# A change to a kernel

A Trainium2 kernel in raw Bass. Each change is traced through the code before it is run; then its result is given, and at the end why.

## The inputs

From the reference program:

~~~python
D_MODEL = 1024
BATCH = 1
SEQ = 1024
DEPTH = 1
BLOCK = 128
HEAD_DIM = 64
A_HEADS = 4
A_QK = 32
A_V = 2 * A_QK
B_QHEADS = 4
B_KVHEADS = 2
B_WINDOW = 128
C_PATTERNS = ((128, 1), (512, 4), (2048, 16))
C_HEADS = 4
D_HEADS = 4
D_TOPK_MAX = 256
IDX_HEADS = 8
IDX_DIM = 32
REL_BUCKETS = 32
REL_MAX_DIST = 2048
A_BIAS0 = 0
B_BIAS0 = A_BIAS0 + A_HEADS
C_BIAS0 = B_BIAS0 + B_QHEADS
D_BIAS0 = C_BIAS0 + len(C_PATTERNS) * C_HEADS
N_BIAS_HEADS = D_BIAS0 + D_HEADS
N_BRANCH = 4
BRANCH_WIDTH = 256
N_EXPERTS = 16
N_GROUPS = 4
EXPERTS_PER_GROUP = N_EXPERTS // N_GROUPS
TOP_K = 2
GROUP_SCORE_TOPK = 2
D_FF_EXPERT = 256
MOE_BLOCK = 128
DEEPNORM_ALPHA = (2 * DEPTH) ** 0.25
DEEPNORM_BETA = (8 * DEPTH) ** -0.25
IN_WIDTH = sum(w for _, w in IN_SPLITS)
kernel_name = 'hybrid_gated_four_mixer_deepnorm_moe'
_drawn_inputs = setup_inputs
def setup_inputs(seed: int = 0) -> dict:
    key = jax.random.key(seed)
    ks = jax.random.split(key, 21)
    L, D, E, F = DEPTH, D_MODEL, N_EXPERTS, D_FF_EXPERT
    def nrm(k, shape, s):
        return jax.random.normal(k, shape, jnp.float32) * s
    return {
        'x': nrm(ks[0], (BATCH, SEQ, D), 1.0),
        'c': nrm(ks[1], (BATCH, D), 1.0),
        'rel_table': nrm(ks[2], (REL_BUCKETS, N_BIAS_HEADS), 0.5),
        'w_router': nrm(ks[3], (D, E), D ** -0.5),
        'b_router': nrm(ks[4], (E,), 0.01),
        'w_ada': nrm(ks[5], (L, D, 6 * D), 0.1 * D ** -0.5),
        'b_ada': nrm(ks[6], (L, 6 * D), 0.01),
        'w_in': nrm(ks[7], (L, D, IN_WIDTH), D ** -0.5),
        'a_lambda_q': nrm(ks[8], (L, 2, A_QK), 0.1),
        'a_lambda_k': nrm(ks[9], (L, 2, A_QK), 0.1),
        'a_subln_g': 1.0 + nrm(ks[10], (L, A_V), 0.01),
        'b_sinks': nrm(ks[11], (L, B_QHEADS), 0.5),
        'w_branch': nrm(ks[12], (L, N_BRANCH, BRANCH_WIDTH, D), BRANCH_WIDTH ** -0.5),
        'w_out': nrm(ks[13], (L, D, D), DEEPNORM_BETA * D ** -0.5),
        'ln1_g': 1.0 + nrm(ks[14], (L, D), 0.01),
        'ln1_b': nrm(ks[15], (L, D), 0.01),
        'w_exp_gate': nrm(ks[16], (L, E, D, F), D ** -0.5),
        'w_exp_up': nrm(ks[17], (L, E, D, F), D ** -0.5),
        'w_exp_down': nrm(ks[18], (L, E, F, D), DEEPNORM_BETA * F ** -0.5),
        'ln2_g': 1.0 + nrm(ks[19], (L, D), 0.01),
        'ln2_b': nrm(ks[20], (L, D), 0.01),
    }
def setup_inputs(seed=0):
    import zlib
    import numpy as np
    out = dict(_drawn_inputs(seed))
    spreads = {}
    factors = {'a_subln_g': 7.229, 'b_sinks': 23.08, 'ln2_g': 32.247, 'ln2_b': 33.487}
    for name, (base, spread) in spreads.items():
        noise = np.random.default_rng([zlib.crc32(name.encode()), seed]).standard_normal(out[name].shape)
        drawn = base * np.exp(spread * noise) if base else spread * noise
        out[name] = __import__('jax').numpy.asarray(drawn.astype(out[name].dtype))
    for name, factor in factors.items():
        out[name] = (out[name] * factor).astype(out[name].dtype)
    return out
~~~

## The kernel

This version passes the check below. Parts that the changes do not touch are left out, as marked.

~~~python
import math
from contextlib import ExitStack
import numpy as np
import concourse.bass as bass
from concourse import mybir
F32 = mybir.dt.float32
ALU = mybir.AluOpType
ACT = mybir.ActivationFunctionType
AX = mybir.AxisListType
P = 128
D = 1024
S = 1024
KT = D // P
NT = S // P
HALF = 512
# ... lines 16 to 22 left out
TOPK = 256
# ... lines 24 to 29 left out
COL = {}
# ... lines 31 to 33 left out
TABLES = (("A", 0, 1024, 1023, 1, 1023), ("B", 4, 256, 255, 1, 127), ("C0", 8, 256, 255, 1, 128),
# ... lines 35 to 39 left out
TAB_W = _o
def table_constants():
    onehot = np.zeros((32, TAB_W), np.float32)
# ... lines 43 to 55 left out
    blockones = np.zeros((P, P), np.float32)
    blockones[:64, :64] = blockones[64:, 64:] = 1.0 / 64
    tri = np.where(np.arange(P)[None, :] <= np.arange(P)[:, None], 0.0, MASKED).astype(np.float32)
    iota = np.broadcast_to(np.arange(16, dtype=np.float32) - 99.0, (P, 16)).copy()
    p = np.arange(P, dtype=np.float32)
    return dict(before=(p[:, None] < p[None, :]).astype(np.float32), ones=np.ones((P, P), np.float32),
                iota_row=np.broadcast_to(p, (P, P)).copy(),
                token_id=(p[:, None] + P * np.arange(NT, dtype=np.float32)[None, :]), onehot=onehot, tabmask=mask, headsel=sel.reshape(4, 256), blockones=blockones,
                ident=np.eye(P, dtype=np.float32), causal=tri, iota=iota)
N_TAB = sum(-(-(x[2] + P) // HALF) for x in TABLES)
def build(nc, t, out, scratch):
    ctx = ExitStack()
    with ctx:
        def sb(name, shape, dt=F32):
            return ctx.enter_context(nc.sbuf_tensor(name, shape, dt))
        def sem(name):
            return ctx.enter_context(nc.semaphore(name))
        KB = 256
        uT_ = sb("uT", [P, KT, S])
        oT_ = sb("oT", [P, 4, 2, S])
        ring_ = sb("ring", [P, 2, KT * HALF])
        qkv_ = sb("qkv", [P, 32 * KB])
        strips_ = sb("strips", [P, 30 * KB])
        SR = sb("SR", [P, 4, S])
        PT = sb("PT", [P, 2, S])
        isel = sb("isel", [P, 4224])
        ident = sb("ident_sb", [P, P])
        causal = sb("causal_sb", [P, P])
        bones = sb("bones_sb", [P, P])
        hsel = sb("hsel_sb", [4, 2, P])
        iota = sb("iota_sb", [P, 16])
        badaT = sb("badaT", [P, 48])
        modT = sb("modT", [P, 48])
        cT = sb("cT", [P, 2, KT])
# ... lines 90 to 95 stand in the diff
        iw = sb("iw", [P, NT, 8])
        mx = sb("mx", [P, 224 + 8])
        negm = sb("negm", [P, 224 + 8])
        den = sb("den", [P, 224 + 8])
        rec = sb("rec", [P, 224 + 8])
        top8 = sb("top8", [P, 8])
        stats = sb("stats", [P, 2, 2, 6])
        mv = sb("mv", [P, 2, 2])
        sd = sb("sd", [P, 2])
        slot_idx = sb("slot_idx", [P, NB], mybir.dt.int32)
        slot_now = sb("slot_now", [P, 2], mybir.dt.int32)
        block_expert = sb("block_expert", [P, NB], mybir.dt.int32)
        block_new = sb("block_new", [P, NB], mybir.dt.int32)
        block_slot = sb("block_slot", [P, NB], mybir.dt.int32)
        dest_idx = sb("dest_idx", [P, 2 * NT], mybir.dt.int32)
        uT, oT = uT_, oT_
        ring = [ring_[:, i, :].rearrange("p (k n) -> p k n", k=KT) for i in range(2)]
# ... lines 113 to 117 left out
        xn = qkv_[:, 0:8 * S].rearrange("p (t n) -> p t n", t=NT)
        mrg = xn
        yacc = xn
        x1 = oT_[:, :, :, :].rearrange("p a b s -> p (a b) s")
        vT = uT_
        stripAD = strips_[:, 0:4 * S].rearrange("p (h s) -> p h s", h=4)
        stripB = strips_[:, 4 * S:5 * S].rearrange("p (h s) -> p h s", h=4)
        stripC = [strips_[:, 5 * S:6 * S].rearrange("p (h s) -> p h s", h=4),
# ... lines 126 to 130 left out
        psT = ctx.enter_context(nc.psum_tensor("psT", [P, S], F32))
        XG, XT, YB = (qkv_[:, 2 * i * S:2 * (i + 1) * S].rearrange("p (r s) -> p r s", r=2) for i in range(3))
        SIG, HN, HT = (qkv_[:, 6 * S + i * HALF:6 * S + (i + 1) * HALF].rearrange("p (r s) -> p r s", r=2) for i in range(3))
        before, ones, iota_row = (SR[:, 3, i * P:(i + 1) * P] for i in range(3))
        token_id = SR[:, 3, 3 * P:3 * P + NT]
        onehots = SR[:, 0:2, :].rearrange("p r s -> p (r s)")
        block_hot = SR[:, 2, 0:2 * NT * NB].rearrange("p (c b) -> p c b", b=NB)
        route = strips_[:, 6 * S:6 * S + 11 * P].rearrange("p (r t e) -> p r t e", r=11, t=NT)
        small = strips_[:, 6 * S + 11 * P:6 * S + 12 * P]
# ... lines 140 to 146 stand in the diff
        lam_sum = sem("lam_sum")
        lam_exp = sem("lam_exp")
        mod_sum = sem("mod_sum")
        mod_ready = sem("mod_ready")
# ... lines 151 to 157 stand in the diff
        relu_taken = sem("relu_taken")
        relu_used = sem("relu_used")
        biased = sem("biased")
        probs_ready = sem("probs_ready")
        diff_ready = sem("diff_ready")
        pT_ready, pT_copied = sem("pT_ready"), sem("pT_copied")
# ... lines 164 to 197 left out
        dve_step, act_step = sem("dve_step"), sem("act_step")
# ... lines 199 to 204 left out
        PROJ = {}
        WITH_ADA = ("C0", "C1", "C2", "A")
# ... lines 207 to 221 left out
        BASE = {"B": 0, "C0": 32, "C1": 64, "C2": 96, "A": 128, "D": 192}
# ... lines 223 to 252 left out
        def tile_tokens(ap, name, j):
            if name == "C1":
                return ap.rearrange("p (a r) -> p r a", r=4)[:, j // 2, (j % 2) * P:(j % 2) * P + P]
            if name == "C2":
                return ap.rearrange("p (a r) -> p r a", r=8)[:, j, :]
            return ap[:, j * P:(j + 1) * P]
        def half_in_order(dst, src, name, hf):
            if name in ("C1", "C2"):
                r = 4 if name == "C1" else 8
# ... lines 262 to 265 left out
        def rows_to_tokens(dst, src, name, hf):
            if name in ("C1", "C2"):
                r = 4 if name == "C1" else 8
# ... lines 269 to 271 left out
        RAW = {"A": 0, "B": 1, "C0": 2, "C1": 0, "C2": 3, "D": 3}
        def stand(eng, n):
            eng.drain().then_inc(phase, 1)
            eng.wait_ge(phase, 5 * n)
        picks = qkv_[:, 0:4 * S].rearrange("p (r s) -> p r s", r=4)
        ytmp = SR[:, 0:2, :]
        yout = qkv_[:, 4 * S:6 * S].rearrange("p (r s) -> p r s", r=2)
        picked = strips_[:, 6 * S + 7 * P:6 * S + 8 * P]
        earlier = PT[:, 1, 0:(NT + 1) * NE]
        topw, rank, blk, moved = (PT[:, 1, 2 * P + 2 * NT * i:2 * P + 2 * NT * (i + 1)] for i in range(4))
        blk_sum = PT[:, 1, 3 * P:3 * P + NB]
# ... lines 283 to 296 stand in the diff
        def blocks(eng, step_of):
            step_of(0, 0, 0)
            step_of(1, 1, 1)
            step_of(2, 0, 2)
            step_of(3, 1, 3)
            with eng.Fori(2, NB // 2) as i:
# ... lines 303 to 310 stand in the diff
            src = scratch["shifted"][h, 0:P * (TAB_W + P)].rearrange("(p n) -> p n", p=P)[:, c0:c0 + width]
            eng.dma_start(dst, src).then_inc(s, 16)
# ... lines 313 to 350 stand in the diff
            sp.wait_ge(gcols_out, 32)
            for r, src in enumerate((scratch["gates"][0:1, :], t["ln1_g"], t["ln1_b"],
                                     scratch["gates"][1:2, :], t["ln2_g"], t["ln2_b"])):
                sp.dma_start(rows[:, r, :], src.broadcast_to([P, D])).then_inc(rows_in, 16)
            for d in range(KT):
                if d >= 2:
                    sp.wait_ge(wb_used, d - 1)
                for b in range(4):
                    c0 = COL["gate"] + b * D + d * P
                    sp.dma_start(ring[d % 2][:, :, b * P:(b + 1) * P],
                                 w[:, c0:c0 + P].rearrange("(k p) n -> p k n", p=P)).then_inc(wb_in[d % 2], 16)
                    sp.dma_start(PT[:, d % 2, b * 256:(b + 1) * 256].rearrange("p (k n) -> p k n", k=2),
                                 t["w_branch"][0, b, :, d * P:(d + 1) * P].rearrange("(k p) n -> p k n", p=P)
                                 ).then_inc(wb_in[d % 2], 16)
            stand(sp, 2)
            for dst, name in ((before, "before"), (ones, "ones"), (iota_row, "iota_row"), (token_id, "token_id")):
                sp.dma_start(dst, t[name]).then_inc(moe_const_in, 16)
            for hf in range(2):
                sp.dma_start(ring[hf], t["w_out"][0][:, hf * HALF:(hf + 1) * HALF]
                             .rearrange("(k p) n -> p k n", p=P)).then_inc(wo_in, 16)
            for j in range(NT):
                if j >= 2:
                    sp.wait_ge(x1_ready, j - 1)
                    sp.dma_start(scratch["x1"][(j - 2) * P:(j - 1) * P, :], x1[:, j - 2, :]).then_inc(x1_out, 16)
                sp.dma_start(SR[:, j % 2, :], t["x"][0, j * P:(j + 1) * P, :]).then_inc(xr_in[j % 2], 16)
            for j in (NT - 2, NT - 1):
                sp.wait_ge(x1_ready, j + 1)
                sp.dma_start(scratch["x1"][j * P:(j + 1) * P, :], x1[:, j, :]).then_inc(x1_out, 16)
            stand(sp, 3)
            sp.dma_start(PT[:, 0, 0:P].rearrange("p (k e) -> p k e", k=KT),
# ... lines 381 to 383 left out
            sp.wait_ge(slots_ready, 1)
            def load_weights(b, r, least):
# ... lines 386 to 389 left out
                if refill(b):
                    sp.wait_ge(gu_ready, b - 1)
# ... lines 392 to 395 left out
                if refill(b):
                    sp.wait_ge(down_ready, b - 1)
                sp.dma_start(down_all[:, bass.ds(slot, 1), :].rearrange("p a (k n) -> p (a k) n", k=2),
                             t["w_exp_down"][0, bass.ds(e, 1), :, :].rearrange("e (k p) n -> p (e k) n", p=P),
                             cond=new).then_inc(e_in[r], 16)
            blocks(sp, load_weights)
            for j in range(NT):
                sp.wait_ge(fin_ready, j + 1)
                sp.dma_start(out[0, j * P:(j + 1) * P, :], yout[:, j % 2, :]).then_inc(out_done[j % 2], 16)
            for o in out_done:
                sp.wait_ge(o, 16 * NT // 2)
        @block.tensor
        def _(pe):
            mm = nc.tensor.matmul
            n_out = 0
# ... lines 411 to 414 left out
            n_ada = 0
            last_pt = {0: 0, 1: 0}
            def landed(n):
                pe.wait_ge(w_landed[n % 2], 16 * sum(len(chunks[i]) for i in range(n % 2, n + 1, 2)))
            def bank():
                if n_out >= 2:
                    pe.wait_ge(out_taken, n_out - 1)
                return pb[n_out % 2]
            def norm_bank():
# ... lines 424 to 435 stand in the diff
                for c in range(0, width + P, HALF):
                    wd = min(HALF, width + P - c)
                    if n >= 2:
                        pe.wait_ge(tab_taken, n - 1)
                    at = TAB_OFF[name] + c
                    mm(psS[n % 2][0:4, 0:wd], PT[0:32, 0, h0:h0 + 4], onehot[:, at:at + wd],
                       start=True, stop=True).then_inc(tab_ready, 1)
# ... lines 443 to 453 stand in the diff
                    o = bank()
                    for q in range(4):
                        last = nc.tensor.transpose(o[:, q * P:(q + 1) * P], xn[:, 4 * hf + q, k * P:(k + 1) * P], ident[:])
                    last.then_inc(out_ready, 1)
                    n_out += 1
            pe.wait_ge(out_taken, n_out)
            def project_T(n, cols, with_ada=False):
                nonlocal n_out, n_ada
                for c in range(cols):
                    for hf in range(2):
                        o = bank()
                        for k in range(KT):
                            last = mm(o[:], ring[n % 2][:, k, c * P:(c + 1) * P], uT[:, k, hf * HALF:(hf + 1) * HALF],
# ... lines 467 to 482 stand in the diff
                    o = bank()
                    for k in range(KT):
                        last = mm(o[:, 0:cols], tile_tokens(uT[:, k, :], name, j), ring[n % 2][:, k, at:at + cols],
                                  start=(k == 0), stop=(k == KT - 1))
                    last.then_inc(out_ready, 1)
                    n_out += 1
            landed(4)
            project_T(4, 3)
            project_V(4, "I", 8, 384)
            pe.drain().then_inc(w_used, 1)
            pe.wait_ge(out_taken, n_out)
            for j in range(2, NT):
                for h in range(8):
# ... lines 496 to 498 left out
                    for c in range(0, (j + 1) * P, HALF):
                        wd = min(HALF, (j + 1) * P - c)
                        last = mm(psS[s % 2][:, c:c + wd], qT[r:r + 32, h // 4, j * P:(j + 1) * P],
# ... lines 502 to 505 left out
            for name in ORDER:
                n = PROJ[name]
                landed(n)
                project_T(n, 2 + KCOLS[name], name in WITH_ADA)
                pe.drain().then_inc(w_used, 1)
                landed(n + 1)
                project_V(n + 1, name, VCOLS[name])
                pe.drain().then_inc(w_used, 1)
                pe.wait_ge(out_taken, n_out)
# ... lines 515 to 549 left out
                def weigh_values(i):
# ... lines 551 to 553 left out
                    pe.wait_ge(pT_copied, BANKS[BASE[name] + (2 * i if name == "A" else i)])
# ... lines 555 to 559 left out
                    last.then_inc(out_ready, 1)
# ... lines 561 to 569 left out
                pe.wait_ge(out_taken, n_out)
                if name in ("B", "D"):
                    pe.wait_ge(cols_ready, 1 if name == "B" else 3)
                    for pr in range(2):
                        for hf in range(2):
                            o = norm_bank()
                            for q in range(4):
                                c0 = (4 * (4 * hf + q) + 2 * pr) * 64
# ... lines 578 to 580 left out
                if name == "C2":
                    for g in range(3):
                        for stat in (mx, den):
                            for hf in range(2):
                                o = norm_bank()
                                for q in range(4):
                                    c0 = BASE[f"C{g}"] + 4 * (4 * hf + q)
# ... lines 588 to 597 left out
                if name == "A":
                    for i in range(4):
                        pe.wait_ge(sq_ready, i + 1)
                        mm(norm_bank(), bones[:], bm[:, i % 2, 0:HALF], start=True, stop=True).then_inc(norm_ready, 1)
# ... lines 602 to 606 left out
            for d in range(KT):
# ... lines 608 to 624 left out
                pe.drain().then_inc(wb_used, 1)
            stand(pe, 2)
            pe.wait_ge(wo_in, 32)
            def to_vT(j):
                nonlocal n_out
                pe.wait_ge(x1_ready, j + 1)
                for hf in range(2):
# ... lines 632 to 635 left out
                    last.then_inc(out_ready, 1)
# ... lines 637 to 649 left out
            pe.wait_ge(out_taken, n_out)
# ... lines 651 to 661 left out
            mm(pb[0][:, P:P + NE], ones, earlier[:, P:P + NE], start=True, stop=True).then_inc(ranks, 1)
# ... lines 663 to 691 left out
            def down(b, r, slot):
# ... lines 693 to 695 left out
                for c in range(2):
                    for f in range(2):
                        last = mm(psS[r][:, c * HALF:(c + 1) * HALF], HT[:, r, f * P:(f + 1) * P],
# ... lines 699 to 713 left out
        def _(act):
            fn = nc.scalar.activation
            n_out = n_self = n_pt = n_vT = 0
            def take(dst, src, scale=1.0, bias=None):
                nonlocal n_out
                act.wait_ge(out_ready, n_out + 1)
                if bias is None:
                    ins = fn(dst, src, ACT.Copy, scale=scale)
                else:
                    ins = fn(dst, src, ACT.Identity, scale=scale, bias=bias)
                ins.then_inc(out_taken, 1)
# ... lines 725 to 750 stand in the diff
                    take(dst[:, hf * HALF:(hf + 1) * HALF], nxt()[:])
            for j in range(NT):
                take(iw[:, j, :], nxt()[:, 0:8])
            s = 0
            for j in range(2, NT):
                for h in range(8):
                    act.wait_ge(scores_ready, s + 1)
                    if s >= 4:
                        act.wait_ge(relu_used, s - 3)
                    fn(SR[:, s % 4, 0:(j + 1) * P], psS[s % 2][:, 0:(j + 1) * P], ACT.Relu).then_inc(relu_taken, 1)
                    s += 1
            for name in ORDER:
                scale = (32 if name == "A" else 64) ** -0.5
                for c in range(2 + KCOLS[name]):
# ... lines 765 to 773 stand in the diff
                def exps(i):
                    h, j, k0, k1 = todo[i]
                    n = (k1 - k0) * P
                    for m in range(2 if name == "A" else 1):
                        a = BASE[name] + (2 * i + m if name == "A" else i)
                        act.wait_ge(biased, a + 1)
                        fn(SR[:, a % 4, 0:n], SR[:, a % 4, 0:n], ACT.Exp, bias=negm[:, a:a + 1],
                           accum_out=den[:, a:a + 1]).then_inc(probs_ready, 1)
                def copy_probs(i):
                    nonlocal n_pt
                    h, j, k0, k1 = todo[i]
                    u = ORDER.index(name) * 32 + i
                    if u >= 2 and i < 2:
                        pass
                    elif i >= 2:
                        act.wait_ge(out_ready, n_out)
                    for b, c in enumerate(range(k0, k1, 4)):
                        wd = (min(c + 4, k1) - c) * P
                        act.wait_ge(pT_ready, n_pt + 1)
                        fn(PT[:, u % 2, b * HALF:b * HALF + wd], psT[:, b * HALF:b * HALF + wd], ACT.Copy).then_inc(pT_copied, 1)
                        n_pt += 1
                def take_output(i):
                    h, j, k0, k1 = todo[i]
                    dst = tile_tokens(oT[:, RAW[name], h // 2, :], name, j)
                    take(dst[(h % 2) * 64:(h % 2) * 64 + 64], nxt()[0:64, 0:P])
# ... lines 799 to 809 left out
                if name == "C2":
                    for g in range(3):
                        act.wait_ge(shift_ready, g + 1)
                        fn(fac[g], fac[g], ACT.Exp).then_inc(shift_exp, 1)
                if name == "A":
                    for i in range(4):
                        act.wait_ge(ms_ready, i + 1)
                        fn(bm[:, i % 2, 0:HALF], bm[:, i % 2, 0:HALF], ACT.Sqrt, bias=epsc[:]).then_inc(rms_ready, 1)
            act.wait_ge(mod_ready, 2)
            for r, c0 in ((0, 16), (1, 40)):
                act.dma_start(scratch["gates"][r].rearrange("(k p) -> p k", p=P), modT[:, c0:c0 + 8],
                              allow_slow_non_contiguous=True).then_inc(gcols_out, 16)
            stand(act, 1)
            for n in range(4 * KT):
# ... lines 824 to 826 left out
                fn(SR[:, n % 4, :], psS[n % 2][:], ACT.Sigmoid).then_inc(sig_ready, 1)
            stand(act, 2)
            def take_vT(j):
                nonlocal n_out
                for hf in range(2):
                    act.wait_ge(out_ready, n_out + 1)
# ... lines 833 to 838 left out
            for j in range(NT):
                act.wait_ge(var_ready, j + 1)
                fn(sd[:, 0:1], mv[:, 0, 1:2], ACT.Sqrt, bias=epsc[:]).then_inc(sd_ready, 1)
# ... lines 842 to 847 left out
            fn(route[:, 0], route[:, 0], ACT.Exp).then_inc(logit_exp, 1)
            def take_rows(b, r, least):
# ... lines 850 to 852 left out
                for k in range(KT):
                    ins = fn(XT[:, r, k * P:(k + 1) * P], psT[:, k * P:(k + 1) * P], ACT.Identity,
                             scale=modT[:, 32 + k:33 + k], bias=modT[:, 24 + k:25 + k])
                ins.then_inc(xt_taken, 1)
            def store_results(b, r):
                act.wait_ge(yb_ready, b + 1)
                act.dma_start(scratch["yb"][bass.ds(b * P, P), :] if not isinstance(b, int) else
                              scratch["yb"][b * P:(b + 1) * P, :], YB[:, r, :]).then_inc(yb_out[r], 16)
            def act_block(b, r, least):
# ... lines 862 to 866 left out
                fn(SIG[:, r, :], pb[r][:, 0:FF], ACT.Sigmoid).then_inc(gsig_ready, 1)
# ... lines 868 to 870 left out
                fn(HT[:, r, :], pb[r][:, 0:FF], ACT.Copy).then_inc(ht_taken, 1)
                if least >= 1:
                    store_results(b - 1, 1 - r)
            take_rows(0, 0, 0)
            blocks(act, act_block)
            store_results(NB - 1, 0)
            for j in range(NT):
                act.wait_ge(var_ready, NT + j + 1)
# ... lines 879 to 884 stand in the diff
            pool.wait_ge(stripD_in, 64)
            n = 0
            for j in range(2, NT):
                pool.wait_ge(sel_ready, j - 1)
                for h in range(4):
                    if n >= 2:
                        pool.wait_ge(biased, BASE["D"] + 8 + n - 1)
                    elif n == 0:
# ... lines 893 to 895 left out
                    nc.gpsimd.tensor_tensor(bm[:, n % 2, 0:wd], stripAD[:, h, S - wd:S], idx_tile(j), ALU.add
# ... lines 897 to 903 left out
            def gather_rows(b, r, least):
# ... lines 905 to 909 left out
                pool.sem_inc(gather_go, 1)
                nc.gpsimd.indirect_dma_start(XG[:, r, :], None, scratch["x1"],
# ... lines 912 to 916 left out
            for c in range(2 * NT):
# ... lines 918 to 920 left out
                nc.gpsimd.indirect_dma_start(picks[:, c % 4, :], None, scratch["yb"],
# ... lines 922 to 924 left out
        def _(dve):
            v = nc.vector
            n_self = 0
            def step(ins):
                nonlocal n_self
                n_self += 1
# ... lines 931 to 943 stand in the diff
                    wd = min(HALF, width + P - c)
                    at = TAB_OFF[name] + c
                    dve.wait_ge(tab_ready, n + 1)
# ... lines 947 to 959 stand in the diff
                acc = idx_tile(j)
                wd = (j + 1) * P
                for h in range(8):
                    dve.wait_ge(relu_taken, s + 1)
                    if h == 0:
                        ins = v.tensor_scalar(acc, SR[:, s % 4, 0:wd], iw[:, j, 0:1], None, ALU.mult)
                    else:
                        ins = v.scalar_tensor_tensor(acc, SR[:, s % 4, 0:wd], iw[:, j, h:h + 1], acc, ALU.mult, ALU.add)
# ... lines 968 to 970 left out
                step(v.tensor_tensor(acc[:, j * P:], acc[:, j * P:], causal[:], ALU.add))
            def top_k(j, r0=0, r1=TOPK // 8):
                acc = idx_tile(j)
                for _ in range(r0, r1):
                    step(v.max(top8[:], acc))
                    step(v.match_replace(acc, top8[:], acc, TAKEN))
                if r1 == TOPK // 8:
                    v.tensor_scalar(acc, acc, TAKEN, MASKED, ALU.not_equal, ALU.mult).then_inc(sel_ready, 1)
            n_norm = n_diff = 0
            def norm_src():
                nonlocal n_norm
# ... lines 982 to 991 stand in the diff
                    dve.wait_ge(stripAD_in, 64)
                if name == "D":
                    step(v.tensor_tensor(modT[:, 16:48], modT[:, 16:48], badaT[:, 16:48], ALU.add))
                    for c0 in (16, 32):
                        step(v.tensor_scalar(modT[:, c0:c0 + 8], modT[:, c0:c0 + 8], 1.0, None, ALU.add))
                    v.tensor_scalar(modT[:, 40:48], modT[:, 40:48], 1.0, None, ALU.add).then_inc(mod_ready, 1)
                    dve.wait_ge(stripD_in, 64)
                for i, (h, j, k0, k1) in enumerate(units(name)):
                    wd = (k1 - k0) * P
                    maps = 2 if name == "A" else 1
                    for m in range(maps):
# ... lines 1003 to 1006 left out
                        if name == "D" and j >= 2:
                            n = 4 * (j - 2) + h
                            dve.wait_ge(bm_ready, n + 1)
                            bias = bm[:, n % 2, 0:wd]
                        else:
                            bias = bias_strip(name, h, wd)
                        v.tensor_tensor_reduce(out=SR[:, a % 4, 0:wd], in0=psS[a % 2][:, 0:wd], in1=bias, scale=1.0,
                                               scalar=sink[:, h:h + 1] if name == "B" else LOWEST,
                                               op0=ALU.add, op1=ALU.max, accum_out=mx[:, a:a + 1]).then_inc(scores_taken, 1)
# ... lines 1016 to 1022 stand in the diff
                        for q in ([i - 1] if i else []) + ([31] if i == 31 else []):
                            hh, jj = q % 4, q // 4
                            wq = (jj + 1) * P
                            a0 = BASE["A"] + 2 * q
                            dve.wait_ge(probs_ready, a0 + 2)
                            step(v.reciprocal(rec[:, a0:a0 + 2], den[:, a0:a0 + 2]))
                            step(v.tensor_tensor(rec[:, a0 + 1:a0 + 2], rec[:, a0 + 1:a0 + 2], lam[:, 3:4], ALU.mult))
                            s0, s1 = a0 % 4, (a0 + 1) % 4
                            step(v.tensor_scalar(SR[:, s1, 0:wq], SR[:, s1, 0:wq], rec[:, a0 + 1:a0 + 2], None, ALU.mult))
                            v.scalar_tensor_tensor(SR[:, s0, 0:wq], SR[:, s0, 0:wq], rec[:, a0:a0 + 1], SR[:, s1, 0:wq],
                                                   ALU.mult, ALU.add).then_inc(diff_ready, 1)
                if name in ("B", "D"):
                    a0 = BASE[name]
                    dve.wait_ge(probs_ready, a0 + 32)
                    if name == "B":
                        dve.wait_ge(sink_exp, 1)
                        step(v.tensor_tensor(den[:, 0:32], den[:, 0:32], rec[:, 0:32], ALU.add))
                    step(v.reciprocal(rec[:, a0:a0 + 32], den[:, a0:a0 + 32]))
                    dve.wait_ge(pT_ready, BANKS[a0 + 31])
                    v.tensor_copy(bcols.rearrange("p (c n) -> p c n", n=64),
                                  rec[:, a0:a0 + 32].unsqueeze(2).broadcast_to([P, 32, 64])).then_inc(cols_ready, 1)
                    for pr in range(2):
                        for hf in range(2):
                            o = oT[:, RAW[name], pr, hf * HALF:(hf + 1) * HALF]
                            v.tensor_tensor(o, norm_src(), o, ALU.mult).then_inc(norm_taken, 1)
                if name == "C2":
                    for g in range(3):
                        for st in (fac[g], fden[g]):
                            for hf in range(2):
                                dst, src = rows_to_tokens(st, norm_src()[0:4, :], f"C{g}", hf)
# ... lines 1053 to 1070 left out
                    for g in range(3):
                        for pr in range(2):
                            for hf in range(2):
                                o = oT[:, RAW[f"C{g}"], pr, hf * HALF:(hf + 1) * HALF]
                                v.tensor_tensor(o, norm_src(), o, ALU.mult).then_inc(norm_taken, 1)
# ... lines 1076 to 1079 left out
                    dve.sem_inc(sum_done, 1)
                if name == "A":
                    for i in range(4):
                        if i == 0:
                            dve.wait_ge(out_taken, OUTS["A"])
                        o = oT[:, 0, i // 2, (i % 2) * HALF:(i % 2 + 1) * HALF]
                        v.tensor_tensor(bm[:, i % 2, 0:HALF], o, o, ALU.mult).then_inc(sq_ready, 1)
                        v.tensor_copy(bm[:, i % 2, 0:HALF], norm_src()).then_inc(norm_taken, 1)
                        dve.wait_ge(norm_taken, n_norm)
                        dve.sem_inc(ms_ready, 1)
# ... lines 1090 to 1092 left out
                    dve.sem_inc(sum_done, 1)
# ... lines 1094 to 1107 left out
            def layer_norm(dst, tmp, r, n):
# ... lines 1109 to 1112 left out
                dve.sem_inc(var_ready, 1)
# ... lines 1114 to 1120 left out
            for j in range(NT):
                dve.wait_ge(y_ready, j + 1)
                v.tensor_tensor(tmp, psS[j % 2][:], rows[:, 0, :], ALU.mult).then_inc(y_taken, 1)
# ... lines 1124 to 1136 left out
            dve.sem_inc(logit_max, 1)
# ... lines 1138 to 1235 left out
            def dve_block(b, r, least):
                dve.wait_ge(gsig_ready, b + 1)
                v.tensor_tensor(SIG[:, r, :], pb[r][:, 0:FF], SIG[:, r, :], ALU.mult).then_inc(silu_ready, 1)
# ... lines 1239 to 1241 left out
                v.tensor_tensor(HN[:, r, :], pb[r][:, FF:2 * FF], SIG[:, r, :], ALU.mult).then_inc(h_ready, 1)
# ... lines 1243 to 1246 left out
            for j in range(NT):
# ... lines 1248 to 1252 left out
                v.scalar_tensor_tensor(y, picks[:, q + 1, :], topw[:, 8 + j:9 + j], y, ALU.mult, ALU.add).then_inc(y_added, 1)
# ... lines 1254 to 1262 left out
def kernel(**inputs):
# ... lines 1264 to 1271 left out
    scratch = {"gtab": nc.dram_tensor("gtab", (4, TAB_W), F32, kind="Internal").ap(),
               "shifted": nc.dram_tensor("shifted", (4, P * (TAB_W + P + 1)), F32, kind="Internal").ap(),
               "x1": nc.dram_tensor("x1_rows", (S, D), F32, kind="Internal").ap(),
               "yb": nc.dram_tensor("block_results", (NB * P, D), F32, kind="Internal").ap(),
               "gates": nc.dram_tensor("gate_rows", (2, D), F32, kind="Internal").ap()}
# ... lines 1277 to 1279 left out
~~~

## The check

Each version is built for the chip and then run in the instruction-level simulator with its race detector on. The run must end, and the outputs must be finite and agree with the reference within bounds. A version can fail by a data race, a semaphore race, a deadlock, NaN or inf, wrong values, a read of memory that it has not written, or a refusal by the build. The simulator fills memory that was never written with NaN and refuses most reads of bytes that still belong to an earlier tile.

## Change 1, to the kernel above

~~~diff
--- before.py
+++ after.py
@@ -90,6 +90,7 @@
         lamq = sb("lamq", [32, 2, 2])
         lam = sb("lam", [P, 4])
         subg = sb("subg", [P, 1])
+        ones_col = sb("ones_col", [P, 1])
         sink = sb("sink", [P, 4])
         epsc = sb("epsc", [P, 1])
         lamw = sb("lamw", [P, 4])
@@ -140,7 +141,11 @@
         pair = [(psT[:, 0:HALF], psT[:, HALF:S]), (pb[0][:], pb[1][:])]
         const_in = sem("const_in")
         x_in = sem("x_in")
+        piece_step, piece_summed = sem("piece_step"), sem("piece_summed")
+        vecs_in, vecs_T, c_ready = sem("vecs_in"), sem("vecs_T"), sem("c_ready")
         w_landed = [sem("w_landed0"), sem("w_landed1")]
+        ada_used = sem("ada_used")
+        ada_summed = sem("ada_summed")
         w_used = sem("w_used")
         cond_ready = sem("cond_ready")
         lam_ops = sem("lam_ops")
@@ -151,7 +156,7 @@
         out_ready, out_taken = sem("out_ready"), sem("out_taken")
         tab_ready, tab_taken, tab_out = sem("tab_ready"), sem("tab_taken"), sem("tab_out")
         stripD_in = sem("stripD_in")
-        ada_in = sem("ada_in")
+        ada_in = [sem("ada_in0"), sem("ada_in1")]
         shifted_out = sem("shifted_out")
         strip_in, stripAD_in = sem("strip_in"), sem("stripAD_in")
         scores_ready, scores_taken = sem("scores_ready"), sem("scores_taken")
@@ -283,14 +288,16 @@
         blk_new = PT[:, 1, 3 * P + 32:3 * P + 32 + NB]
         blk_tmp = PT[:, 1, 3 * P + 64:3 * P + 64 + NB]
         blk_cmp = PT[:, 1, HALF:HALF + NB * NE].rearrange("p (b e) -> p b e", e=NE)
-        ada_w = PT[:, :, :].rearrange("p r (k n) -> p (r k) n", n=256)
+        ada_acc = oT_[:, 0, :, :].rearrange("p a s -> p (a s)")
+        ada_w = [PT[:, i, :].rearrange("p (k n) -> p k n", n=P) for i in range(2)]
         onehot = SR[0:32, :, :].rearrange("p r s -> p (r s)")[:, 0:TAB_W]
         relt = PT[0:32, 0, 0:24]
         bcols = SR[:, 0:2, :].rearrange("p r (c n) -> p (r c n)", n=64)
         fac = [SR[0:4, g, :] for g in range(3)]
         fmax = SR[0:4, 3, :]
         fden = [PT[0:4, 0, :], PT[0:4, 1, :], bm[0:4, 0, :]]
-        N_CONST = 15
+        N_CONST = 12
+        vecs = PT[0:56, 1, HALF:HALF + P]
         down_all = isel[:, 0:4 * S].rearrange("p (r n) -> p r n", r=2)
         def refill(b):
             return not isinstance(b, int) or b >= 2
@@ -303,8 +310,8 @@
                 step_of(i * 2, 0, 2)
                 step_of(i * 2 + 1, 1, 3)
             step_of(NB - 1, 0, NB - 1)
-        OUTS = {"A": 16 + 6 + NT + 16 + 5 * (8 + NT + 32)}
-        ADA_AT = {name: 16 + 6 + NT + 4 * i + (i + 1) * (8 + NT + 32) for i, name in enumerate(WITH_ADA)}
+        OUTS = {"A": 16 + 6 + NT + 32 + 5 * (8 + NT + 32)}
+        ADA_AT = {name: 16 + 6 + NT + 8 * i + (i + 1) * (8 + NT + 32) for i, name in enumerate(WITH_ADA)}
         def strip(eng, dst, name, h, s):
             width = {x[0]: x[2] for x in TABLES}[name]
             c0 = TAB_OFF[name] + P - 1
@@ -313,38 +320,41 @@
         block = ctx.enter_context(nc.Block())
         @block.sync
         def _(sp):
-            for a, b in ((ident[:], t["ident"]), (causal[:], t["causal"]), (bones[:], t["blockones"]),
-                         (hsel[:], t["headsel"].rearrange("h (a p) -> h a p", a=2)), (iota[:], t["iota"]),
-                         (onehot, t["onehot"]), (relt, t["rel_table"]),
-                         (isel[0:4, 0:TAB_W], t["tabmask"]),
-                         (cT[:, 0, :], t["c"][0].rearrange("(k p) -> p k", p=P)),
-                         (badaT[:], t["b_ada"][0].rearrange("(k p) -> p k", p=P)),
-                         (lamq[:, 0, :], t["a_lambda_q"][0].rearrange("m d -> d m")),
-                         (lamq[:, 1, :], t["a_lambda_k"][0].rearrange("m d -> d m")),
-                         (subg[0:64, :], t["a_subln_g"][0].rearrange("(d a) -> d a", a=1)),
-                         (subg[64:128, :], t["a_subln_g"][0].rearrange("(d a) -> d a", a=1)),
-                         (sink[:], t["b_sinks"][0:1, :].broadcast_to([P, 4]))):
-                sp.dma_start(a, b, allow_slow_non_contiguous=True).then_inc(const_in, 16)
             def chunk(n):
-                if n >= 2:
-                    sp.wait_ge(w_used, n - 1)
+                if 2 <= n < 6:
+                    sp.wait_ge(ada_used, n - 1)
+                elif n >= 6:
+                    sp.wait_ge(w_used, n - 5)
                 for src, c0, wd, at in chunks[n]:
                     sp.dma_start(ring[n % 2][:, :, at:at + wd],
                                  src[:, c0:c0 + wd].rearrange("(k p) n -> p k n", p=P)).then_inc(w_landed[n % 2], 16)
             chunk(0)
             chunk(1)
-            for j in range(NT):
-                sp.dma_start(xn[:, j, :], t["x"][0, j * P:(j + 1) * P, :]).then_inc(x_in, 16)
-            for n in range(2, PROJ["C0"] + 2):
+            for n in range(2, 5):
+                chunk(n)
+            sp.wait_ge(tab_taken, N_TAB)
+            sp.dma_start(scratch["gtab"], isel[0:4, 0:TAB_W]).then_inc(tab_out, 16)
+            sp.wait_ge(tab_out, 16)
+            for h in range(4):
+                sp.dma_start(scratch["shifted"][h, 0:P * (TAB_W + P + 1)].rearrange("(p n) -> p n", p=P)[:, 0:TAB_W],
+                             scratch["gtab"][h:h + 1, :].broadcast_to([P, TAB_W])).then_inc(shifted_out, 16)
+            chunk(5)
+            sp.wait_ge(shifted_out, 64)
+            for h in range(4):
+                strip(sp, stripB[:, h, :], "B", h, strip_in)
+                for g in range(3):
+                    strip(sp, stripC[g][:, h, :], f"C{g}", h, strip_in)
+                strip(sp, stripAD[:, h, :], "A", h, stripAD_in)
+            for n in range(6, PROJ["C0"] + 2):
                 chunk(n)
             for i, name in enumerate(WITH_ADA):
-                for c in range(4):
-                    sp.wait_ge(out_ready, ADA_AT[name] + 3 * c)
-                    if name == "A" and c == 0:
+                for m in range(8):
+                    sp.wait_ge(out_ready, ADA_AT[name] + max(0, 2 * m - 2))
+                    if name == "A" and m == 0:
                         sp.wait_ge(norm_taken, 4 + 24)
-                    c0 = 2 * D + (4 * i + c) * 256
-                    sp.dma_start(ada_w, t["w_ada"][0][:, c0:c0 + 256].rearrange("(k p) n -> p k n", p=P)
-                                 ).then_inc(ada_in, 16)
+                    c0 = 2 * D + (8 * i + m) * P
+                    sp.dma_start(ada_w[m % 2], t["w_ada"][0][:, c0:c0 + P].rearrange("(k p) n -> p k n", p=P)
+                                 ).then_inc(ada_in[m % 2], 16)
                 for n in range(PROJ[name] + 2, PROJ[name] + 4):
                     chunk(n)
             stand(sp, 1)
@@ -424,12 +434,8 @@
                 if n_norm >= 2:
                     pe.wait_ge(norm_taken, n_norm - 1)
                 return psT[:, (n_norm % 2) * HALF:(n_norm % 2 + 1) * HALF]
-            def mod_columns(o, n):
-                for m in range(4):
-                    for k in range(KT):
-                        last = mm(o[:, m:m + 1], ring[n % 2][:, k, m * P:(m + 1) * P],
-                                  cT[:, 1, k:k + 1], start=(k == 0), stop=(k == KT - 1))
-                return last
+            pe.wait_ge(vecs_in, 48)
+            nc.tensor.transpose(psT[:, 0:56], vecs, ident[0:56, 0:56]).then_inc(vecs_T, 1)
             pe.wait_ge(const_in, 16 * N_CONST)
             n = 0
             for name, h0, width, *_ in TABLES:
@@ -443,11 +449,11 @@
                     n += 1
             pe.wait_ge(lam_ops, 1)
             mm(psT[:, HALF:HALF + 2], PT[0:32, 1, 0:P], PT[0:32, 1, P:P + 2], start=True, stop=True).then_inc(lam_sum, 1)
-            pe.wait_ge(cond_ready, 1)
-            for c in range(4):
-                landed(c)
-                mod_columns(psT[:, 4 * c:4 * c + 4], c).then_inc(w_used, 1)
-            pe.drain().then_inc(mod_sum, 1)
+            for m in range(2 * KT):
+                if m % 4 == 0:
+                    pe.wait_ge(ada_summed, m // 4 + 1)
+                last = mm(psT[:, m:m + 1], ada_acc[:, m * P:(m + 1) * P], ones_col[:], start=True, stop=True)
+            last.then_inc(mod_sum, 1)
             pe.wait_ge(x_in, 16 * NT)
             for k in range(KT):
                 for hf in range(2):
@@ -467,16 +473,12 @@
                                       start=(k == 0), stop=(k == KT - 1))
                         last.then_inc(out_ready, 1)
                         n_out += 1
-                    if with_ada:
-                        pe.wait_ge(ada_in, 16 * (n_ada + 1))
-                        o = bank()
-                        for m in range(2):
-                            for k in range(KT):
-                                last = mm(o[:, m:m + 1], ada_w[:, k, m * P:(m + 1) * P], cT[:, 1, k:k + 1],
-                                          start=(k == 0), stop=(k == KT - 1))
-                        last.then_inc(out_ready, 1)
-                        n_out += 1
-                        n_ada += 1
+                        if with_ada:
+                            i = n_ada % 2
+                            pe.wait_ge(piece_summed, n_ada + 1)
+                            mm(bank()[:, 0:1], ada_w[i][:, 0, :], ones_col[:], start=True, stop=True).then_inc(out_ready, 1)
+                            n_out += 1
+                            n_ada += 1
             def project_V(n, name, cols, at=0):
                 nonlocal n_out
                 for j in range(NT):
@@ -725,26 +727,28 @@
                 n_out += 1
             def nxt():
                 return pb[n_out % 2]
-            act.wait_ge(const_in, 16 * N_CONST)
+            act.dma_start(vecs[0:48, :], t["b_ada"][0].rearrange("(k p) -> k p", p=P)).then_inc(vecs_in, 16)
+            act.dma_start(vecs[48:56, :], t["c"][0].rearrange("(k p) -> k p", p=P)).then_inc(vecs_in, 16)
+            act.dma_start(ident[:], t["ident"]).then_inc(vecs_in, 16)
+            for a, b in ((lamq[:, 0, :], t["a_lambda_q"][0].rearrange("m d -> d m")),
+                         (lamq[:, 1, :], t["a_lambda_k"][0].rearrange("m d -> d m")),
+                         (onehot, t["onehot"]), (relt, t["rel_table"]), (isel[0:4, 0:TAB_W], t["tabmask"]),
+                         (causal[:], t["causal"]), (bones[:], t["blockones"]),
+                         (hsel[:], t["headsel"].rearrange("h (a p) -> h a p", a=2)), (iota[:], t["iota"]),
+                         (subg[0:64, :], t["a_subln_g"][0].rearrange("(d a) -> d a", a=1)),
+                         (subg[64:128, :], t["a_subln_g"][0].rearrange("(d a) -> d a", a=1)),
+                         (sink[:], t["b_sinks"][0:1, :].broadcast_to([P, 4]))):
+                act.dma_start(a, b, allow_slow_non_contiguous=True).then_inc(const_in, 16)
+            for j in range(NT):
+                act.dma_start(xn[:, j, :], t["x"][0, j * P:(j + 1) * P, :]).then_inc(x_in, 16)
+            act.wait_ge(c_ready, 1)
             fn(cT[:, 1, :], cT[:, 0, :], ACT.Exp, scale=-1.0).then_inc(act_step, 1)
-            act.wait_ge(lam_sum, 1)
-            fn(lam[:, 0:2], psT[:, HALF:HALF + 2], ACT.Exp).then_inc(lam_exp, 1)
             act.wait_ge(mod_ready, 1)
             for k in range(KT):
                 for hf in range(2):
                     take(uT[:, k, hf * HALF:(hf + 1) * HALF], nxt()[:], scale=modT[:, 8 + k:9 + k], bias=modT[:, k:k + 1])
-            act.wait_ge(tab_taken, N_TAB)
-            act.dma_start(scratch["gtab"], isel[0:4, 0:TAB_W]).then_inc(tab_out, 16)
-            act.wait_ge(tab_out, 16)
-            for h in range(4):
-                act.dma_start(scratch["shifted"][h, 0:P * (TAB_W + P + 1)].rearrange("(p n) -> p n", p=P)[:, 0:TAB_W],
-                             scratch["gtab"][h:h + 1, :].broadcast_to([P, TAB_W])).then_inc(shifted_out, 16)
-            act.wait_ge(shifted_out, 64)
-            for h in range(4):
-                strip(act, stripB[:, h, :], "B", h, strip_in)
-                for g in range(3):
-                    strip(act, stripC[g][:, h, :], f"C{g}", h, strip_in)
-                strip(act, stripAD[:, h, :], "A", h, stripAD_in)
+            act.wait_ge(lam_sum, 1)
+            fn(lam[:, 0:2], psT[:, HALF:HALF + 2], ACT.Exp).then_inc(lam_exp, 1)
             for c in range(3):
                 for hf in range(2):
                     dst = qT[:, c, :] if c < 2 else ikT
@@ -765,9 +769,9 @@
                     for hf in range(2):
                         dst, src = half_in_order(qT[:, c, :] if c < 2 else kT[:, c - 2, :], nxt()[:], name, hf)
                         take(dst, src, scale=scale if c < 2 else 1.0)
-                    if name in WITH_ADA:
-                        c0 = 16 + 8 * WITH_ADA.index(name) + 2 * c
-                        take(modT[:, c0:c0 + 2], nxt()[:, 0:2])
+                        if name in WITH_ADA:
+                            c0 = 16 + 8 * WITH_ADA.index(name) + 2 * c + hf
+                            take(modT[:, c0:c0 + 1], nxt()[:, 0:1])
                 for j in range(NT):
                     take(V[:, j, 0:VCOLS[name]], nxt()[:, 0:VCOLS[name]])
                 todo = list(units(name))
@@ -879,6 +883,16 @@
                 fn(sd[:, 0:1], mv[:, 0, 1:2], ACT.Sqrt, bias=epsc[:]).then_inc(sd_ready, 1)
         @block.gpsimd
         def _(pool):
+            pool.wait_ge(cond_ready, 1)
+            for m in range(32):
+                piece = ada_w[m % 2]
+                pool.wait_ge(ada_in[m % 2], 16 * (m // 2 + 1))
+                nc.gpsimd.tensor_tensor(piece, piece, cT[:, 1, :].unsqueeze(2).broadcast_to([P, KT, P]), ALU.mult
+                                        ).then_inc(piece_step, 1)
+                for i, n in enumerate((4, 2, 1)):
+                    pool.wait_ge(piece_step, 3 * m + i + 1)
+                    nc.gpsimd.tensor_tensor(piece[:, 0:n, :], piece[:, 0:n, :], piece[:, n:2 * n, :], ALU.add
+                                            ).then_inc(piece_step if n > 1 else piece_summed, 1)
             pool.wait_ge(a_biased, 1)
             for h in range(4):
                 strip(pool, stripAD[:, h, :], "D", h, stripD_in)
@@ -931,13 +945,26 @@
                 ins.then_inc(dve_step, 1)
                 dve.wait_ge(dve_step, n_self)
             v.memset(epsc[:], EPS)
-            dve.wait_ge(const_in, 16 * N_CONST)
-            v.memset(PT[0:32, 1, 0:P], 1.0)
-            v.tensor_tensor(PT[0:32, 1, P:P + 2], lamq[:, 0, :], lamq[:, 1, :], ALU.mult).then_inc(lam_ops, 1)
+            v.memset(ones_col[:], 1.0)
+            dve.wait_ge(vecs_T, 1)
+            v.tensor_copy(badaT[:], psT[:, 0:48])
+            v.tensor_copy(cT[:, 0, :], psT[:, 48:56]).then_inc(c_ready, 1)
             dve.wait_ge(act_step, 1)
             step(v.tensor_scalar(cT[:, 1, :], cT[:, 1, :], 1.0, None, ALU.add))
             step(v.reciprocal(cT[:, 1, :], cT[:, 1, :]))
             v.tensor_tensor(cT[:, 1, :], cT[:, 1, :], cT[:, 0, :], ALU.mult).then_inc(cond_ready, 1)
+            dve.wait_ge(cond_ready, 1)
+            for n in range(4):
+                acc = ada_acc[:, n * HALF:(n + 1) * HALF]
+                dve.wait_ge(w_landed[n % 2], 16 * (n // 2 + 1))
+                step(v.tensor_scalar(acc, ring[n % 2][:, 0, :], cT[:, 1, 0:1], None, ALU.mult))
+                for k in range(1, KT):
+                    step(v.scalar_tensor_tensor(acc, ring[n % 2][:, k, :], cT[:, 1, k:k + 1], acc, ALU.mult, ALU.add))
+                dve.sem_inc(ada_used, 1)
+                dve.sem_inc(ada_summed, 1)
+            dve.wait_ge(const_in, 16 * N_CONST)
+            v.memset(PT[0:32, 1, 0:P], 1.0)
+            v.tensor_tensor(PT[0:32, 1, P:P + 2], lamq[:, 0, :], lamq[:, 1, :], ALU.mult).then_inc(lam_ops, 1)
             n = 0
             for name, h0, width, *_ in TABLES:
                 for c in range(0, width + P, HALF):
@@ -947,13 +974,13 @@
                     v.tensor_tensor(isel[0:4, at:at + wd], psS[n % 2][0:4, 0:wd], isel[0:4, at:at + wd], ALU.add
                                     ).then_inc(tab_taken, 1)
                     n += 1
+            dve.wait_ge(mod_sum, 1)
+            step(v.tensor_tensor(modT[:, 0:16], psT[:, 0:16], badaT[:, 0:16], ALU.add))
+            v.tensor_scalar(modT[:, 8:16], modT[:, 8:16], 1.0, None, ALU.add).then_inc(mod_ready, 1)
             dve.wait_ge(lam_exp, 1)
             step(v.tensor_tensor(lam[:, 2:3], lam[:, 1:2], lam[:, 0:1], ALU.subtract))
             step(v.tensor_scalar(lam[:, 3:4], lam[:, 2:3], -LAM0, None, ALU.add))
             step(v.tensor_scalar(subg[:], subg[:], 1.0 - LAM0, None, ALU.mult))
-            dve.wait_ge(mod_sum, 1)
-            step(v.tensor_tensor(modT[:, 0:16], psT[:, 0:16], badaT[:, 0:16], ALU.add))
-            v.tensor_scalar(modT[:, 8:16], modT[:, 8:16], 1.0, None, ALU.add).then_inc(mod_ready, 1)
             dve.wait_ge(tab_out, 16)
             s = 0
             for j in range(2, NT):
@@ -982,10 +1009,10 @@
                 dve.wait_ge(norm_ready, n_norm + 1)
                 n_norm += 1
                 return psT[:, ((n_norm - 1) % 2) * HALF:((n_norm - 1) % 2 + 1) * HALF]
-            TOPS = {"B": (), "C0": (2, 3), "C1": (4,), "C2": (5,), "A": (6,), "D": ()}
+            TOPS = {"B": ((2,), (3, 0, 16)), "C0": ((3, 16), (4,)), "C1": ((5,),), "C2": ((6,),), "A": ((7,),), "D": ()}
             for name in ORDER:
-                for j in TOPS[name]:
-                    top_k(j)
+                for part in TOPS[name]:
+                    top_k(*part)
                 if name == "B":
                     dve.wait_ge(strip_in, 16 * 16)
                 if name == "A":
@@ -1016,7 +1043,6 @@
                         dve.wait_ge(scores_taken, a + 1)
                         v.tensor_scalar(negm[:, a:a + 1], mx[:, a:a + 1], -1.0, None, ALU.mult).then_inc(biased, 1)
                     if name == "A":
-                        top_k(NT - 1, i, i + 1)
                         if i == 31:
                             dve.wait_ge(biased, a + 1)
                             dve.sem_inc(a_biased, 1)
~~~

### Trace

**Step 1. The diff in order.**
- New SBUF `ones_col` [P,1]. New semaphores: `piece_step`, `piece_summed`, `vecs_in`, `vecs_T`, `c_ready`, `ada_used`, `ada_summed`. `ada_in` becomes a pair.
- `ada_acc` views `oT_[:,0]` (2048 columns). `ada_w` is one [P,8,128] piece per PT row. `vecs` is PT[0:56,1,512:640]. `N_CONST` becomes 12. `OUTS` and `ADA_AT` change.
- sync: the constant and x loads leave, `chunk` waits change, table and strip DMAs arrive, and there are 32 ada pieces instead of 16.
- tensor: a transpose into psT[:,0:56], mod sums through `ones_col`, and one piece matmul per (c, hf).
- scalar: issues vecs, constants and x; the lam exp moves after the uT takes; single-column modT takes.
- gpsimd: scales and folds the pieces.
- vector: badaT and cT come from psT, `ada_acc` is accumulated, mod moves before lam, and the `TOPS` parts change.

**Step 2. Space.** The large tensors uT, oT, ring and qkv make 131072 bytes. Adding strips 30720, SR 16384, PT 8192 and isel 16896 gives 203264. The three squares add 1536 and hsel 1024, giving 205824. iota, badaT, modT and cT add 512, the small ones at `lamq` to `lamw` about 72, iw 256, the four statistics 3712, and top8, stats, mv and sd 152. That is 210528. The index tensors, with NB near 31 (its constant is left out), add about 570, for about 211100. Against about 212,800 usable bytes, `ones_col` fits even padded. Unseen tensors could only be small, since the earlier version also had to fit.

**Step 3. Constants.** The scalar list holds lamq twice, onehot, relt, tabmask, causal, bones, hsel, iota, subg twice and sink: 12, equal to `N_CONST`. vecs_in gets b_ada, c and ident: 48, which is what PE waits for. b_ada is 6144 = 48·128 and c is 8·128, so rows 0..55 are all written before the transpose. Its output is [128,56] with a 56-square identity. Scalar no longer waits on `const_in`. Does it read a constant early? Its later sink work comes after `lam_sum`, which follows `lam_ops`, issued by DVE after `const_in`. Covered.

**Step 4. The conditioning vector.** DVE copies badaT, then cT[:,0] with `c_ready`. Scalar waits for it, does Exp and increments `act_step`. DVE steps twice, multiplies with `cond_ready`, then itself waits `cond_ready` 1 before reading cT[:,1] as a scalar pointer. That wait is one of the cures that the Trainium skill's VectorE page names for a same-engine scalar operand read stale.

**Step 5. Ring and `ada_acc`.** For n=0 DVE waits w_landed[0]≥16, for n=1 w_landed[1]≥16, for n=2 32, for n=3 32. The contents of `chunks[0..3]` are left out; the old four 128-column groups per chunk fit one 512-wide entry each. Chunk 2 waits ada_used 1, chunk 3 waits 2, chunk 4 waits 3 and chunk 5 waits 4, each being the release of chunk n-2. So 16 on w_landed[0] can come only from chunk 0. Chunk 6 waits w_used 1, given after `project_V(4)`; chunk 7 waits 2, after B's `project_T`; chunk 8 waits 3. The old form had four more w_used increments and waited n-1, so the shift is consistent. Every accumulation is a `step`, and the `sem_inc` follows its wait, hence completion.

**Step 6. The mod sums.** For m=0, 4, 8 and 12 PE waits ada_summed 1..4. The product `ada_acc` block transposed times ones sums partitions into psT[:,m], which is column m·128+p. Each matmul has its own start, so clearing the bank's bits harms no partial sum. Are the old psT[:,0:56] contents still being read? DVE's copies precede its `ada_summed` increments. `ones_col` was set still earlier. `mod_sum` sits on the last matmul, and matmuls complete in order. The lam result lives in columns 512.., another bank, until scalar reads it; PE next writes psT for probabilities, after `out_taken` values later than that read.

**Step 7. Start-up cycle?** PE's table loop waits DVE, which first finishes `ada_acc` (needing ring DMAs, PE's transpose before that loop and scalar's Exp), then `lam_ops`, then takes tables. PE lam and mod sums follow, DVE gives mod_ready, scalar drains 16 banks, then does the lam exp, and DVE continues at `lam_exp`. Sync sends chunks 2 to 4 before `tab_taken`, needing only `ada_used` 3. No circle. DVE overwrites isel only after `tab_out` 16, and strips read scratch after shifted_out 64. strip_in totals 16 DMAs, matching `16 * 16`.

**Step 8. Piece loads.** Names use i=0..3 and m=0..7, so columns run 2048 to 6143. Outputs before C0: 16+6+8 plus one name at 48, which is `ADA_AT` with i=0. Each later name adds 48+8. Within a name, piece j's matmul is output base+2(j+1). Piece m reuses the buffer of m-2, whose output is base+2m-2, exactly the wait. m=2 waits base+2; m=7 waits base+12, piece 5's output. m=0 and m=1 wait the base, when the previous name's last value product has read PT. For A, norm_taken 28 is B's 4 plus C2's 12+12, so the fden rows in PT are finished. `OUTS["A"]` = 30+32+240 includes all 32 piece outputs.

**Step 9. gpsimd.** Waits on ada_in[m%2] are 16, 16, 32, 32, ..., 256 for m=31; each parity receives 16 DMAs. piece_step rises three per piece: for m=0 the adds wait 1, 2, 3; for m=31, 94, 95, 96. These are true completion waits between Pool instructions. The last add raises `piece_summed`, and PE waits n_ada+1. Operands are fp32 SBUF, the zero step sits in the last dimension, and there is no PSUM. Names have 8 pieces, so parity persists. Scalar overwrites PT only after `pT_ready`, behind PE's piece matmuls. Pool reaches `a_biased` after A's pieces, which do not depend on D.

**Step 10. Output pairing.** PE emits main then piece for each hf; scalar takes main then one column at 16+8i+2c+hf. Columns 16..47 are covered once, then DVE adds badaT for D after the `OUTS["A"]` wait.

**Step 11. Selection.** j=2 full, j=3 rounds 0..15 then 16..31, and 4, 5, 6, 7 full: six `sel_ready` increments in j order, ahead of D. Dropping the interleaved `top_k` removes waits between A units, but the diff reads still wait `probs_ready` a0+2 and use steps. SR slot reuse rests on lines 1003 to 1006, left out and unchanged.

**Step 12. Weighing.** No fault was met. The riskiest access is the piece DMA into a PT row that PE and gpsimd still use; it is closed by `sp.wait_ge(out_ready, ADA_AT[name] + max(0, 2 * m - 2))`. Residual doubt lies in left-out aliases and chunk contents. The forecast is a pass.

Verdict before the run: it passes the check (chance of passing: 84 in 100).

### Result

The version passed the check.

## Why change 1 passed

A near version failed with a data race:

~~~text
RaceCondition: Single-core race (core 0)
READ(cT) without proper synchronization with prior op WRITE(cT) which is DVE instruction #7, but this READ is only synchronized with DVE instructions through #6.
Prior Instruction I-9241 : DVE TensorTensor wait:S[dve_step]>=2 out=[dt.float32@cT_set+8:[[16, 128], [1, 8]]] in=[dt.float32@cT_set+8:[[16, 128], [1, 8]], dt.float32@cT_set:[[16, 128], [1, 8]]] op=AluOpType.mult  update:S[cond_ready]++1
[cut]
~~~

From that version to this one:

~~~diff
--- before.py
+++ after.py
@@ -954,4 +954,5 @@
             step(v.reciprocal(cT[:, 1, :], cT[:, 1, :]))
             v.tensor_tensor(cT[:, 1, :], cT[:, 1, :], cT[:, 0, :], ALU.mult).then_inc(cond_ready, 1)
+            dve.wait_ge(cond_ready, 1)
             for n in range(4):
                 acc = ada_acc[:, n * HALF:(n + 1) * HALF]
~~~

The easiest place to break is the hand-over of the conditioning vector inside the vector engine's own stream. `v.tensor_tensor(cT[:, 1, :], cT[:, 1, :], cT[:, 0, :], ALU.mult).then_inc(cond_ready, 1)` is not wrapped in `step`, so `step` adds no wait on its completion behind it. The new `ada_acc` loop then uses `cT[:, 1, 0:1]` as a per-partition scalar in `step(v.tensor_scalar(acc, ring[n % 2][:, 0, :], cT[:, 1, 0:1], None, ALU.mult))`. The line `dve.wait_ge(cond_ready, 1)` between them keeps it right.

The near version lacks only that line. Its message names the multiply, `DVE instruction #7`, as the write, and a read of `cT` synchronized only through #6. The count agrees: two memsets, two copies, the add, the reciprocal, then the multiply. The message as cut does not name the reader; it is likely that first `tensor_scalar`. The wait on `w_landed` before it orders a ring DMA, not the multiply.

The message and the Trainium skill's VectorE page support the rule: a read on VectorE of what it wrote itself needs a wait or an explicit drain, and a [P,1] scalar operand read by the next op without a semaphore was measured stale. In the gpsimd stream, `pool.wait_ge(cond_ready, 1)` gives the same order.

On a chip. No chip run of this version is shown, and a pass in the simulator leaves that open.

The trace in hindsight. The forecast was right. Step 4 decided it: it names the vector engine's own `cond_ready` wait and the scalar operand it protects, which is what the near run confirms. The piece waits (base+12 for m=7), the Pool waits (94, 95, 96 for m=31) and the 16 `strip_in` DMAs recount correctly. Step 12 ranks the piece DMA as riskiest; the near run shows a failure at the `cond_ready` wait, and none is shown for the DMA.

Step 5 rested on the left-out contents of `chunks`, step 11 on left-out SR slot waits, and step 2 on a guessed NB and unseen tensors. Step 10's column cover needs `KCOLS`, which is not printed. The pass settles these for the simulator only.

To carry over. When a change makes an engine read a result it wrote itself just before, above all as a [P,1] scalar operand on VectorE, check that this engine has a wait that follows from the producer's completion (its own increment is the plainest) or an explicit drain in between, since a wait on a semaphore that does not follow from that write, such as the ring DMA's here, does not order it.
